# A change to a kernel

A Trainium2 kernel in Tile. Each change is traced through the code before it is run; then its result is given, and at the end why.

## The inputs

From the reference program:

~~~python
D_MODEL = 1024
BATCH = 1
SEQ = 512
DEPTH = 2
N_A_LAYERS = DEPTH // 2
N_B_LAYERS = DEPTH - N_A_LAYERS
N_DENSE_FFN = (DEPTH + 1) // 2
N_MOE_FFN = DEPTH // 2
S5_GROUP = 16
S5_GROUPS = D_MODEL // S5_GROUP
S5_STATE = 64
S5_DT_MIN = 1e-3
S5_DT_MAX = 1e-1
MLA_HEADS = 8
QK_NOPE = 128
QK_ROPE = 64
V_DIM = 128
Q_LORA = 256
KV_LORA = 128
ROPE_THETA = 10000.0
Q_BLOCK = 128
FFN_DIM = 2816
N_EXPERTS = 8
TOP_K = 2
EXPERT_DIM = 3584
ROUTE_BLOCK = 128
ALPHA = (2.0 * DEPTH) ** 0.25
BETA = (8.0 * DEPTH) ** -0.25
LN_EPS = 1e-5
RMS_EPS = 1e-6
kernel_name = 'yoco_s5_mla_moe_deepnorm'
~~~

The reference program's inputs, by name, type and shape:

~~~text
x: float32 [1, 512, 1024]
s5_lam_re: float32 [1, 64, 64]
s5_lam_im: float32 [1, 64, 64]
s5_log_step: float32 [1, 64]
s5_b_re: float32 [1, 64, 64, 16]
s5_b_im: float32 [1, 64, 64, 16]
s5_c_re: float32 [1, 64, 16, 64]
s5_c_im: float32 [1, 64, 16, 64]
s5_d: float32 [1, 1024]
s5_w_glu: float32 [1, 1024, 2048]
mla_q_w_a: float32 [1, 1024, 256]
mla_q_norm: float32 [1, 256]
mla_q_w_b: float32 [1, 256, 1536]
mla_o_w: float32 [1, 1024, 1024]
kv_w_a: float32 [1024, 192]
kv_norm: float32 [128]
kv_w_b: float32 [128, 2048]
ffn_w_in: float32 [1, 1024, 5632]
ffn_w_out: float32 [1, 2816, 1024]
moe_router: float32 [1, 1024, 8]
moe_w_in: float32 [1, 8, 1024, 7168]
moe_w_out: float32 [1, 8, 3584, 1024]
ln_g: float32 [2, 2, 1024]
ln_b: float32 [2, 2, 1024]
~~~

## The kernel

This version passes the check below. Parts that the changes do not touch are left out, as marked.

~~~python
import math
from contextlib import ExitStack
import concourse.bass as bass
import concourse.tile as tile
from concourse import mybir
F = mybir.dt.float32
R = mybir.dt.float32r
H = mybir.dt.float16
I32 = mybir.dt.int32
AF = mybir.ActivationFunctionType
OP = mybir.AluOpType
AX = mybir.AxisListType
D = 1024
KD = 8
SEQ = 512
TT = 4
G, NP, GC = 64, 64, 16
L = 8
NJ = SEQ // L
FFN = 2816
NF = FFN // 128
HEADS = 8
NE = 8
ED = 3584
# ... lines 25 to 30 stand in the diff
LAST = RANKS[-1]
TAIL = 10
WAIT = 4
LNE = 400
STEPS = [s.split() for s in "S0,m0 S1,Q0 m1,Q1,S2,m2 r0,e0 Q2,S3,m3 e1,Q3,,r2 n2 n3".split(",")]
MOE = [rc for ph in PLAN for rc in sorted(((r, c) for c in range(NCH) for r in ph),
       key=lambda rc: ((rc[1] + 0.5) * (1 - TAIL / NCH if ph == PLAN[-1] and rc[0] != LAST else 1), -rc[1]))]
# ... lines 38 to 46 left out
MLA_ORDER = "O0 R0 s0 s0 O1 R1 s1 s0 s1 O2 R2 s2 s1 s2 T0 O3 R3 s3 s2 s3 p0 T1 s3 g0 a0 T2 a1 A0 T3 a2 A1 r0 a3 q0 A2 r1 v0 q1 v1 t0 A3 r2 v2 t1 q2 r3 k0 v3 t2 q3 t3"
GLU_ORDER = "M0 c2 E0 s0 M1 M2 E1 s1 s0 s1 s0 s1 T0 E2 s2 s2 T1 M3 E3 s2 s3 s3 s3 a0 T2 T3 a1 b0 c4 c3 b1"
# ... lines 49 to 57 left out
class Stream:
# ... lines 59 to 62 left out
    def load(self, upto, alloc=None):
        while self.loaded < min(upto, len(self.chunks)):
            i = self.loaded
            dst = alloc() if alloc else self.k.big.tile([128, 2048], F, name="raw", tag="r8", bufs=6)
# ... lines 67 to 71 left out
    def convert(self, upto, alloc=None, scale=None):
        nc = self.k.nc
        while self.split < min(upto, len(self.chunks)):
# ... lines 75 to 96 left out
    def get(self, i, ahead=True):
        self.convert(i + (2 if ahead else 1))
        self.load(i + (4 if ahead else 3))
        return self.out.pop(i)
class Kernel:
# ... lines 102 to 106 left out
    def pool(self, name, side, **kw):
        p = self.tc.alloc_tile_pool(name=name, bufs=1, side=side, **kw)
        self.pools.append(p)
        return p
    def close(self):
        for p in reversed(self.pools):
            if not p._released:
                p.release()
# ... lines 115 to 117 left out
    def consts(self):
        nc = self.nc
        p = self.cp = self.pool("consts", "left")
        jp = p.tile([128, 128], I32, name="jp")
        nc.gpsimd.iota(jp, pattern=[[1, 128]], base=0, channel_multiplier=-1)
        self.ident = p.tile([128, 128], F, name="ident")
        nc.vector.tensor_scalar(self.ident, jp, 0.0, None, op0=OP.is_equal)
        self.identr = p.tile([128, 128], R, name="identr")
        nc.vector.tensor_scalar(self.identr, jp, 0.0, None, op0=OP.is_equal)
        self.identh = p.tile([128, 128], H, name="identh")
        nc.vector.tensor_scalar(self.identh, jp, 0.0, None, op0=OP.is_equal)
        self.maskr = p.tile([128, 128], R, name="maskr")
        nc.vector.tensor_scalar(self.maskr, jp, 0.0, NEG, op0=OP.is_gt, op1=OP.mult)
        self.before = p.tile([128, 128], H, name="before")
        nc.vector.tensor_scalar(self.before, jp, 0.0, None, op0=OP.is_gt)
        self.ones = p.tile([128, 128], H, name="ones")
        nc.vector.memset(self.ones, 1.0)
        self.sm = self.pool("small", "left")
    def small(self, shape, name, dtype=F, bufs=4):
        return self.sm.tile(shape, dtype, name=name, tag=name, bufs=bufs)
    def rsqrt(self, vs, mul, add):
        V = self.nc.vector
# ... lines 140 to 143 left out
        for v, h, y, t in w:
            V.tensor_scalar(y.bitcast(I32), h.bitcast(I32), -0.5, RSQRT, op0=OP.mult, op1=OP.add)
        for _ in range(3):
# ... lines 147 to 164 left out
    def ln(self, x, sums, t=None, by=1.0):
        V = self.nc.vector
        m = self.ln_sq(x, sums)
        if t is not None:
# ... lines 169 to 171 left out
        if t is None:
# ... lines 173 to 176 left out
        if t is None:
# ... lines 178 to 181 left out
    def ln_sq(self, x, sums):
        nc = self.nc
        V = nc.vector
# ... lines 185 to 187 left out
        else:
            V.tensor_reduce(nm, sums, axis=AX.X, op=OP.add)
# ... lines 190 to 193 left out
    def ln_norm(self, ms, by=1.0):
        nc = self.nc
        rs = self.rsqrt([ss for _, _, ss in ms], 1.0 / D, 1e-5 * by * by)
        nbs = [self.small([128, 1], "ln_nb") for _ in ms]
        for (x, nm, ss), r, nb in zip(ms, rs, nbs):
            nc.vector.tensor_mul(nb, nm, r)
        for (x, nm, ss), r, nb in zip(ms, rs, nbs):
            nc.scalar.activation(x, x, AF.Identity, scale=r, bias=nb)
# ... lines 202 to 220 left out
    def warm(self, n):
        p = self.bank("warm").rearrange("p (a b) -> p a b", a=4)
        for _ in range(n):
            self.nc.tensor.matmul(p, self.identr, self.identr[:, None].to_broadcast([128, 4, 128]), start=True, stop=True)
    def mm3(self, out, lh, ll, rh, rl, first, last, **kw):
        mm = self.nc.tensor.matmul
        mm(out, lh, rh, start=first, stop=False, **kw)
        mm(out, lh, rl, start=False, stop=False, **kw)
        mm(out, ll, rh, start=False, stop=last, **kw)
# ... lines 230 to 234 left out
    def glu_mms(self, acc, tt, kp, w):
        ts = slice(tt * 128, (tt + 1) * 128)
        for j in range(2):
            k = 2 * kp + j
            o = k % 4 * 512
            self.mm3(acc, self.xh[:, k, ts], self.xl[:, k, ts], w[0][:, o:o + 512], w[1][:, o:o + 512], k == 0, k == KD - 1)
    def glu_quarter(self, q, st, before=None):
        acc = [self.bank("glu") for _ in range(TT)]
# ... lines 243 to 251 left out
    def glu_last(self, st):
        ws = [st.out.pop(i) for i in (6, 7)]
        first = {}
        ln, acc = {}, {}
        room = self.slot("room", F)
# ... lines 257 to 287 left out
    def ffn_chunks(self):
        w = self.A["ffn_w_in"][0].rearrange("(k p) (v f) -> p k v f", p=128, v=2)
        c = []
        for f in range(NF):
            c.append([(w[:, :, v, f * 128:(f + 1) * 128], v * 1024, (v + 1) * 1024,
                       lambda d: d.rearrange("p (k f) -> p k f", k=KD)) for v in range(2)])
# ... lines 294 to 300 left out
    def ffn_f(self, f, w, t0, t1):
# ... lines 302 to 305 left out
        for v, p in enumerate((pg, pu)):
            for k in range(KD):
                c = slice(v * 1024 + k * 128, v * 1024 + (k + 1) * 128)
                self.mm3(p, wh[:, c], wl[:, c], self.xh[:, k, t0:t1], self.xl[:, k, t0:t1], k == 0, k == KD - 1)
# ... lines 310 to 312 left out
        if f // 2 not in self.h:
            h = self.slot("ffh", low=f >= 16).rearrange("p (f a t) -> p f a t", a=2, f=4)
# ... lines 315 to 319 left out
    def wf(self):
        w = self.wp.tile([128, 2, 2048], H, name="wf", tag="wf", bufs=2)
        return w[:, 0], w[:, 1]
    def slot(self, name, dtype=H, low=False):
        shape = [128, 4096 if dtype == H else 2048]
        if low:
            return self.sl.tile(shape, dtype, name=name, tag="s8", bufs=2)
        return self.sp.tile(shape, dtype, name=name, tag="s8", bufs=9)
    def pair(self):
        w = self.slot("wp")
        return w[:, :2048], w[:, 2048:]
    def ffn_out(self, st, ahead):
        nchunk = NF // 2
        acc = [[self.bank() for _ in range(2)] for _ in range(TT)]
        for c in range(nchunk - 2):
# ... lines 335 to 338 left out
            ahead(c)
# ... lines 340 to 351 left out
    def residual(self, tt, acc, t=None):
# ... lines 353 to 377 left out
    def mla_setup(self):
        nc = self.nc
        mp = self.mp = self.pool("mla", "left")
# ... lines 381 to 389 left out
    def mla_room(self):
        self.ch, self.cl = (t.rearrange("p (k t) -> p k t", k=4) for t in self.pair())
        self.qa = [t.rearrange("p (k t) -> p k t", k=4) for t in self.pair()]
        self.nt = self.slot("nt", F)
        self.rq = [self.slot("rq", F, low=True) for _ in range(2)]
    def mla_a(self, tt, wa):
# ... lines 396 to 398 left out
        for k in range(KD):
            for c0, c1, n, base in ((0, 192, 192, 0), (192, 448, 256, 768)):
                wh, wl = wa[k // 4]
                o = base + (k % 4) * n
                self.mm3(p[:, c0:c1], self.xh[:, k, ts], self.xl[:, k, ts], wh[:, o:o + n], wl[:, o:o + n],
                         k == 0 and c0 == 0, k == KD - 1, skip_group_check=True)
# ... lines 405 to 424 left out
    def mla_a2(self, tt, n4):
# ... lines 426 to 432 left out
        nc.vector.tensor_sub(self.cl[:, :, ts], pv, self.ch[:, :, ts])
    def mla_rope_q(self, tt, w):
# ... lines 435 to 438 left out
        for k in range(2):
            self.mm3(p, self.ch[:, k, ts], self.cl[:, k, ts], wh[:, k * 512:(k + 1) * 512],
                     wl[:, k * 512:(k + 1) * 512], k == 0, k == 1)
        r = self.rq[tt % 2]
        q4, t2 = (r[:, i * 512:(i + 1) * 512].rearrange("p (h v n) -> p h v n", h=HEADS, v=2) for i in range(2))
# ... lines 444 to 448 left out
        nc.vector.tensor_mul(t2, sw, sin)
        nc.vector.tensor_mul(q4, p4, cos)
        P.tensor_add(q4, q4, t2)
    def mla_rope_s(self, tt):
        nc = self.nc
        r = self.rq[tt % 2]
        qs = r[:, 1024:1536].bitcast(H).rearrange("p (h v n) -> p h v n", h=HEADS, v=2)
# ... lines 456 to 458 left out
    def mla_rope_t(self, tt):
        nc = self.nc
        ts = slice(tt * 128, (tt + 1) * 128)
        for hf in range(2):
            pt = self.ps.tile([128, 512], H, name="ps", tag="ps", bufs=8)
            qs = self.rq[tt % 2][:, 1024:1536].bitcast(H)
# ... lines 465 to 468 left out
    def mla_v(self, tt, w):
        nc = self.nc
        ts = slice(tt * 128, (tt + 1) * 128)
        for hg in range(2):
# ... lines 473 to 475 left out
            self.mm3(p, self.ch[:, 2, ts], self.cl[:, 2, ts], w[0][:, hs], w[1][:, hs], True, True)
            self.parts(vh[:, tt], vl[:, tt], p, 1.0 / WS)
    def mla_qk(self, h, wq, wk):
        nc = self.nc
        out = self.slot("qk")[:, :2048].rearrange("p (a t) -> p a t", a=4)
        p = [self.bank() for _ in range(2)]
        for k in range(2):
            s = slice(k * 1024 + h * 128, k * 1024 + (h + 1) * 128)
            self.mm3(p[0], wq[0][:, s], wq[1][:, s], self.ch[:, k], self.cl[:, k], k == 0, k == 1)
        s = slice(h * 128, h * 128 + 128)
        self.mm3(p[1], wk[0][:, s], wk[1][:, s], self.ch[:, 2], self.cl[:, 2], True, True)
# ... lines 487 to 492 left out
    def mla_scores(self, h, qb, qk):
# ... lines 494 to 502 left out
        mm(p[:, :n], qa, self.cl[:, 3, :n], start=False, stop=True)
        return p
    def mla_soft(self, qb, p):
# ... lines 506 to 508 left out
        nc.vector.tensor_reduce(nm, p[:, :n], axis=AX.X, op=OP.max, negate=True)
# ... lines 510 to 551 left out
    def mla(self, st):
        nc = self.nc
        c0 = self.c_mla
        X = self.X
        ln, acc, n4, w = {}, {}, {}, {}
        self.tp.release()
# ... lines 558 to 571 left out
        room = [self.slot("room", F)]
# ... lines 573 to 592 left out
        def val(tt):
            if not self.v:
                for hg in range(2):
                    t = self.slot("v1") if hg else self.big.tile([128, 4096], H, name="v0", tag="r8", bufs=6)
# ... lines 597 to 613 left out
        pt = self.slot("pt", low=True)
        self.pt = [pt[:, :2048], pt[:, 2048:]]
        del pt
        ep = self.pool("softmax", "left")
# ... lines 618 to 621 left out
        part = {}
        def out_part(tt, c):
            if tt not in part:
                part[tt] = [self.bank() for _ in range(2)]
            self.out_mms(part[tt], (self.xh[:, 2 * c:2 * c + 2], self.xl[:, 2 * c:2 * c + 2]), tt, wo[c], c == 0, c == 3)
        for h in range(HEADS + 1):
            if h == HEADS:
                qk = self.qa = self.ch = self.cl = None
# ... lines 630 to 645 left out
            for qb in range(TT):
                if h < HEADS:
                    p = self.mla_scores(h, qb, qk)
                if h:
                    low = self.mla_pt(qb)
                soft = [m for m in soft if next(m)]
                if h:
                    low()
# ... lines 654 to 670 left out
        ep.release()
        wo.append(st.out.pop(c0 + 9))
        self.route_setup()
        room = self.slot("room", F)[:, :D]
# ... lines 675 to 694 left out
        wo.clear()
        self.route_l(2)
        self.route_t(3)
        self.route_l(3)
        self.route_x(3)
        self.dump("x3", X)
    def route_setup(self):
# ... lines 702 to 708 stand in the diff
        if tt == 0:
            self.nc.sync.dma_start(self.XD[SEQ:], self.X[:, 0])
    def route_t(self, tt):
        nc = self.nc
        x = self.X[:, tt]
        xt = self.x3t[:, tt % 2]
        for hf in range(2):
# ... lines 716 to 724 left out
    def route_l(self, tt):
        nc = self.nc
        if self.lg is None:
# ... lines 728 to 730 left out
        for k in range(KD):
            nc.tensor.matmul(lg[:, tt * NE:(tt + 1) * NE], xt[:, k], self.wr[:, k], start=k == 0, stop=k == KD - 1)
    def route_x(self, tt):
        nc = self.nc
        x = self.X[:, tt]
        nc.scalar.activation(self.xfh[:, tt], x, AF.Copy, scale=XS)
        nc.vector.scalar_tensor_tensor(self.xfl[:, tt], x, XS, self.xfh[:, tt], op0=OP.mult, op1=OP.subtract)
    def route(self, lg):
        nc = self.nc
        p = self.rp
        V = nc.vector
        bc = lambda a, s: a.to_broadcast(s)
# ... lines 743 to 751 stand in the diff
        def t2(name, n=TT):
            return p.tile([128, n], F, name=name)
        ev = self.iof[:, :NE]
        em = p.tile([128, NE], F, name="em")
        V.tensor_scalar(em, ev, -64.0, None, op0=OP.add)
        emb = bc(em[:, None, :], s3)
        lt = t3("lt")
        V.tensor_copy(lt, lg[:, :TT * NE].rearrange("p (t e) -> p t e", t=TT))
        m0, m1, l2 = t2("f0"), t2("f1"), t3("l2")
        M = p.tile(s3, H, name="M")
        V.tensor_reduce(m0, lt, axis=AX.X, op=OP.max)
        V.tensor_tensor(l2, lt, bc(m0[:, :, None], s3), op=OP.is_equal)
        V.scalar_tensor_tensor(l2, l2, -3.0e38, lt, op0=OP.mult, op1=OP.add)
        V.tensor_reduce(m1, l2, axis=AX.X, op=OP.max)
        V.tensor_tensor(M, lt, bc(m1[:, :, None], s3), op=OP.is_ge)
        mc = p.tile([128, TT + 1, NE], H, name="mc")
        with nc.allow_low_precision("small integers"):
            V.tensor_reduce(mc[:, TT], M.rearrange("p t e -> p e t"), axis=AX.X, op=OP.add)
        pc = self.bank()
        nc.tensor.matmul(pc[:, 0:NE], self.ones, mc[:, TT], start=True, stop=True)
# ... lines 772 to 777 left out
        s88 = [128, NE, NE]
        key = t2("key", NE)
        V.scalar_tensor_tensor(key, pc[:, :NE], 8.0, ev, op0=OP.mult, op1=OP.subtract)
        gt = p.tile(s88, F, name="gt")
        V.tensor_tensor(gt, bc(key[:, None, :], s88), bc(key[:, :, None], s88), op=OP.is_gt)
        rk = t2("rk", NE)
        V.tensor_reduce(rk, gt, axis=AX.X, op=OP.add)
        rh = p.tile(s88, F, name="rh")
        V.tensor_tensor(rh, bc(rk[:, None, :], s88), bc(ev[:, :, None], s88), op=OP.is_equal)
        tmp = p.tile(s88, F, name="tmp88")
        V.tensor_mul(tmp, rh, bc(ev[:, None, :], s88))
        ordf = t2("ordf", NE)
        V.tensor_reduce(ordf, tmp, axis=AX.X, op=OP.add)
        self.order = p.tile([128, NE], I32, name="order")
        V.tensor_copy(self.order, ordf)
        pm = t3("pm")
        V.scalar_tensor_tensor(pm, pp[:, :TT * NE].rearrange("p (t e) -> p t e", t=TT), 1.0, M, op0=OP.add, op1=OP.mult)
        self.pr = p.tile([128, TT, NE], F, name="pr")
        s4 = [128, TT, NE, NE]
        t4 = p.tile(s4, F, name="t4")
# ... lines 798 to 823 stand in the diff
            self.gs = p.tile([128, 2 * NE], F, name="gs")
            yield
            m, oh = [], []
            cur = lt
            for i in range(2):
                mi = t2(f"m{i}")
                V.tensor_reduce(mi, cur, axis=AX.X, op=OP.max)
                eq = t3(f"eq{i}")
                V.tensor_tensor(eq, cur, bc(mi[:, :, None], s3), op=OP.is_equal)
                V.tensor_mul(eq, eq, emb)
                ix = t2(f"ix{i}")
                V.tensor_reduce(ix, eq, axis=AX.X, op=OP.min)
                o = t3(f"oh{i}")
                V.tensor_tensor(o, emb, bc(ix[:, :, None], s3), op=OP.is_equal)
# ... lines 838 to 840 left out
                if i == 0:
                    cur = t3("lb")
                    V.scalar_tensor_tensor(cur, o, -3.0e38, lt, op0=OP.mult, op1=OP.add)
            d = t2("gd")
            V.tensor_sub(d, m[1], m[0])
            e = t2("ge")
            nc.scalar.activation(e, d, AF.Exp)
            g = [t2("g0"), t2("g1")]
# ... lines 849 to 852 left out
            t = t3("tg")
            self.G = t3("Gd")
            V.tensor_mul(self.G, oh[0], bc(g[0][:, :, None], s3))
            V.tensor_mul(t, oh[1], bc(g[1][:, :, None], s3))
            V.tensor_add(self.G, self.G, t)
            aux = self.aux = p.tile([128, TT, NE, 5], H, name="aux")
# ... lines 859 to 861 left out
            V.tensor_mul(t4, bc(rh[:, None], s4), bc(self.G[:, :, None, :], s4))
            V.tensor_reduce(t, t4, axis=AX.X, op=OP.add)
# ... lines 864 to 870 left out
            free = p.tile([128, 2], F, name="free")
            nc.gpsimd.iota(free[:, 0:1], pattern=[[1, 1]], base=SEQ, channel_multiplier=1,
                           allow_small_or_imprecise_dtypes=True)
            V.tensor_scalar(free[:, 1:2], free[:, 0:1], -1.0, None, op0=OP.mult)
            yield
            self.free = free
        return keep, late
# ... lines 878 to 884 stand in the diff
        yield
        wt = self.hp.tile([128, 3], F, name="wt", tag="wt", bufs=2)
        for s0 in range(0, cap, 128):
            n = min(128, cap - s0)
            ps = self.gbank()
            for tt in range(TT):
                nc.tensor.matmul(ps[:n, :5], sel[:, tt, s0:s0 + n], self.aux[:, tt, r], start=tt == 0, stop=tt == TT - 1)
            j = 2 * r + (s0 > 0)
            w = wt[:n]
            V.tensor_scalar(w[:, 0:1], ps[:n, 1:2], self.free[:n, 1:2], self.free[:n, 0:1], op0=OP.mult, op1=OP.add)
            V.tensor_add(w[:, 1:2], w[:, 0:1], ps[:n, 0:1])
            V.tensor_reduce(w[:, 2:3], ps[:n, 2:5], axis=AX.X, op=OP.add)
            V.tensor_copy(self.at[:n, j:j + 1], w[:, 1:2])
# ... lines 898 to 911 stand in the diff
        yield
        t = self.xep.tile([128, 2 * KD * max(CAPS)], H, name="xe", tag="xe", bufs=4)[:, :2 * KD * cap]
        t = t.rearrange("p (a k s) -> p a k s", a=2, k=KD)
        n = min(512 // cap, 4)
        for part, x in enumerate((self.xfh, self.xfl)):
            for k0 in range(0, KD, n):
                k1 = min(k0 + n, KD)
                p = self.gbank()
                for k in range(k0, k1):
                    for tt in range(TT):
                        nc.tensor.matmul(p[:, (k - k0) * cap:(k - k0 + 1) * cap], x[:, tt, k * 128:(k + 1) * 128],
                                         sel[:, tt, :cap], start=tt == 0, stop=tt == TT - 1)
                pv = p[:, :(k1 - k0) * cap].rearrange("p (k s) -> p k s", s=cap)
                if share and (part + k0 // n) % 2:
                    nc.vector.tensor_copy(t[:, part, k0:k1], pv)
                else:
                    nc.scalar.activation(t[:, part, k0:k1], pv, AF.Copy)
                if k1 == KD and part:
                    self.xe[r] = (t[:, 0], t[:, 1])
# ... lines 931 to 937 stand in the diff
        while self.nload < min(upto, 3 * NE * NCH):
# ... lines 939 to 952 stand in the diff
        if i >= NE * NCH:
            return
        raw = self.mraw.pop((i, part))
        if part == 0:
            w = self.wp.tile([128, 2, 2, KD * CH], H, name="wi", tag="wf", bufs=2)
            w = [w[:, 0], w[:, 1]]
            w += [self.op.tile([128, 2 * D], H, name=n, tag=n, bufs=3) for n in ("woh", "wol")]
# ... lines 960 to 962 left out
        nc.scalar.activation(hi, raw, AF.Copy, scale=WS)
        self.mlo.append((3 * i + part, lo, raw, hi))
    def moe_lo(self):
        if self.mlo:
            n, lo, raw, hi = self.mlo.pop(0)
            self.nc.vector.scalar_tensor_tensor(lo, raw, WS, hi, op0=OP.mult, op1=OP.subtract)
            self.moe_load(n + 7)
# ... lines 970 to 976 stand in the diff
        for v in range(2):
            for k in range(KD):
                s = slice(k * CH + ft * 128, k * CH + (ft + 1) * 128)
                self.mm3(p[:, v * cap:(v + 1) * cap], wih[:, v, s], wil[:, v, s], xh[:, k], xl[:, k],
                         k == 0, k == KD - 1)
        sg = self.hp.tile([128, max(CAPS)], F, name="hs", tag="hs", bufs=3)[:, :cap]
        h = self.hp.tile([128, max(CAPS)], F, name="hf", tag="hf", bufs=3)[:, :cap]
        nc.scalar.activation(sg, p[:, :cap], AF.Silu, scale=1.0 / (WS * XS))
        nc.vector.scalar_tensor_tensor(h, p[:, cap:2 * cap], HS / (WS * XS), sg, op0=OP.mult, op1=OP.mult)
        hh = self.hp.tile([128, max(CAPS)], H, name="hh", tag="hh", bufs=5)[:, :cap]
        hl = self.hp.tile([128, max(CAPS)], H, name="hl", tag="hl", bufs=5)[:, :cap]
        nc.vector.tensor_copy(hh, h)
        nc.vector.tensor_sub(hl, h, hh)
# ... lines 990 to 996 stand in the diff
            n = 2 if direct else 3
            self.y[r] = self.py.tile([128, n, 512], F, name=f"y{n}", tag=f"y{n}", bufs=1)
        y = self.y[r]
        for ft in range(2):
            hh, hl = self.mh.pop((i, ft))
            first, last = c == 0 and ft == 0, c == NCH - 1 and ft == 1
            if direct:
                for hf in range(2):
                    s = slice(ft * D + hf * 512, ft * D + (hf + 1) * 512)
                    self.mm3(y[:cap, hf], hh, hl, woh[:, s], wol[:, s], first, last)
                continue
            for dt in range(KD):
                b, o = divmod(dt, 3)
                s = slice(ft * D + dt * 128, ft * D + (dt + 1) * 128)
# ... lines 1011 to 1023 stand in the diff
            for hf in range(2):
                nc.scalar.activation(yr[:cap, hf * 512:(hf + 1) * 512], y[:cap, hf], AF.Identity,
                                     scale=self.gs[:cap, 2 * r:2 * r + 1])
            self.moe_add(r, 0, yr)
            return
        ys = self.hp.tile([128, 3, 512], F, name="ys", tag="ys", bufs=1)
        for b in range(3):
            n = (2 if b == 2 else 3) * cap
            nc.scalar.activation(ys[:, b, :n], y[:, b, :n], AF.Copy)
# ... lines 1033 to 1039 stand in the diff
            yr = self.hp.tile([128, D], F, name="yr", tag="yr", bufs=2)
            for hf in range(2):
                p = self.gbank()
                for i in range(4):
                    b, o = divmod(hf * 4 + i, 3)
                    nc.tensor.transpose(p[:n, i * 128:(i + 1) * 128], ys[:, b, o * cap + s0:o * cap + s0 + n], self.ident)
                j = 2 * r + (s0 > 0)
                nc.scalar.activation(yr[:n, hf * 512:(hf + 1) * 512], p[:n], AF.Identity, scale=self.gs[:n, j:j + 1])
                if hf:
                    self.moe_add(r, s0, yr)
                yield
# ... lines 1051 to 1058 stand in the diff
        v = self.va = self.xep.tile([128, KD * max(CAPS)], F, name="va", tag="xe", bufs=4)[:cap, :D]
        nc.gpsimd.indirect_dma_start(out=v, out_offset=None, in_=self.XD,
                                     in_offset=bass.IndirectOffsetOnAxis(ap=self.at[:cap, 2 * LAST:2 * LAST + 1], axis=0))
        nc.gpsimd.tensor_scalar(v, v, ALPHA, None, op0=OP.mult)
        sums, nm, ss, nb, sc = (self.hp.tile([128, TT], F, name="sum_" + n) for n in "abcde")
        self.sums = ss
        for _ in range(WAIT):
            yield
        def norm(tt, cut):
            if cut:
                nc.scalar.activation(acc[tt], acc[tt], AF.Identity, scale=sc[:, tt:tt + 1], bias=nb[:, tt:tt + 1])
            else:
                nc.gpsimd.tensor_scalar(acc[tt], acc[tt], sc[:, tt:tt + 1], nb[:, tt:tt + 1], op0=OP.mult, op1=OP.add)
# ... lines 1072 to 1081 left out
        def root(t0):
            c = slice(t0, t0 + 2)
            rs, = self.rsqrt([ss[:, c]], 1.0 / D, 1e-5)
            V.tensor_mul(nb[:, c], nm[:, c], rs)
# ... lines 1086 to 1088 left out
            end(tt, 0)
        self.ends = [lambda: end(2, LNE), lambda: end(3, LNE)]
        for step in STEPS:
            for f, tt in step:
                {"S": first, "m": mean, "Q": second, "r": root, "e": early, "n": lambda t: norm(t, 1)}[f](int(tt))
            yield
    def moe(self, late):
# ... lines 1096 to 1102 stand in the diff
                pass
        for part in range(3):
            self.moe_conv(0, part)
            self.moe_lo()
# ... lines 1107 to 1113 stand in the diff
        steps = [2 * (NCH * len(ph) - 1) for ph in PLAN]
        done = [0] * len(PLAN)
        at = [0] * len(PLAN)
        rows = []
        def fill(i, ft):
            p = phase[min(i, tot - 1)]
            for _ in range(2 if i > others else ft):
                if rows and next(rows[0], True) is True:
                    rows.pop(0)
            at[p] += 1
            if p == len(PLAN) - 1 and (rows or i <= others + 1):
                at[p] -= 1
                return
            if p == len(PLAN) - 1:
                steps[p] = pieces[p]
            while work[p] and done[p] * steps[p] < pieces[p] * at[p]:
                done[p] += 1
# ... lines 1131 to 1138 stand in the diff
                rows.append(self.where(RANKS[0]))
            if i < tot:
                self.moe_conv(i + 1, 1)
                self.moe_lo()
                self.moe_in(i, 0)
                self.moe_conv(i + 1, 2)
                self.moe_lo()
# ... lines 1146 to 1153 left out
            if i > 0:
                self.moe_out(i - 1)
                r, c = MOE[i - 1]
                if c == NCH - 1 and r != LAST:
                    self.moe_y(r)
                    if r in self.ys:
                        rows.append(self.moe_rows(r))
                    if r == RANKS[0]:
                        rows += [self.where(q) for q in RANKS[1:]]
        for w in [rows] + work:
            for g in w:
                list(g)
    def finish(self):
# ... lines 1167 to 1173 stand in the diff
        v = self.va
        sums = self.small([128, 2], "res_s")[:cap]
        for hf in range(2):
            c = slice(hf * 512, (hf + 1) * 512)
            V.scalar_tensor_tensor(v[:, c], y[:cap, hf], self.gs[:cap, 2 * LAST:2 * LAST + 1], v[:, c], op0=OP.mult, op1=OP.add,
                                   accum_out=sums[:, hf:hf + 1])
        m = self.ln_sq(v, sums)
        self.ends[0]()
        self.ln_norm([m])
        self.ends[1]()
        self.ln_gb(v)
        nc.gpsimd.indirect_dma_start(out=self.out.rearrange("b s d -> (b s) d"),
                                     out_offset=bass.IndirectOffsetOnAxis(ap=self.at[:cap, 2 * LAST:2 * LAST + 1], axis=0), in_=v, in_offset=None)
        def check(c, ss):
            n = ss.shape[0]
            ok = self.small([128, TT], "ok")[:n, :ss.shape[1]]
            V.tensor_scalar(ok, ss, 3.0e38, None, op0=OP.is_lt)
            V.tensor_scalar(bad[:n, c], ok, -1.0, 1.0, op0=OP.mult, op1=OP.add)
        V.tensor_copy(bad[:, TT + 1:], self.over)
        check(slice(0, TT), self.sums)
        check(slice(TT, TT + 1), m[2])
        ps = self.gbank()
# ... lines 1196 to 1204 stand in the diff
        reg = nc.values_load(flag[0:1, 0:1], min_val=0, max_val=1,
                             skip_runtime_bounds_check_because="the result of a comparison")
        with tc.If(reg > 0):
            p = self.pool("general", "right")
            ps = self.pool("general_ps", None, space=bass.MemoryType.PSUM)
            X = self.X
            xt = p.tile([128, KD, 512], F, name="gxt")
# ... lines 1212 to 1216 left out
            def weights(src, c=slice(0, 512), t=None):
                t = p.tile([128, 512], F, name="gw0", tag="gw0", bufs=2) if t is None else t
                nc.sync.dma_start(t[:, c], src)
                return t
            def tile(name, *shape):
                return p.tile([128, *shape], F, name=name, tag=name, bufs=1)
# ... lines 1223 to 1233 left out
            def norm(rows, layer, which):
# ... lines 1235 to 1237 left out
                for tt in range(TT):
                    sums = self.small([128, 1], "fin_s")
                    V.tensor_reduce(sums, rows[:, tt], axis=AX.X, op=OP.add)
                    list(self.ln(rows[:, tt], sums))
            def gated(w_in, w_out, nf, gate):
                wi = w_in.rearrange("(k p) (v f) -> p k v f", p=128, v=2)
                wo = w_out.rearrange("(f p) d -> p f d", p=128)
                with tc.For_i(0, nf, 1) as f:
                    w = tile("gw", KD, 2, 128)
# ... lines 1247 to 1250 left out
                    b = [bank() for _ in range(2)]
                    for v in range(2):
                        for k in range(KD):
                            mm(b[v], w[:, k, v], xt[:, k], start=k == 0, stop=k == KD - 1)
# ... lines 1255 to 1257 left out
                    for tt in range(TT):
                        for hf in range(2):
# ... lines 1260 to 1262 left out
                            if gate is None:
# ... lines 1264 to 1277 left out
            for c in (slice(0, 512), slice(512, 1024)):
                b = [[bank() for _ in range(TT)] for _ in range(2)]
                for k in range(KD):
                    for v in range(2):
                        w = weights(wg[k // 2, k % 2, :, :, v, c])
                        for tt in range(TT):
                            mm(b[v][tt], xt[:, k, tok(tt)], w, start=k == 0, stop=k == KD - 1)
# ... lines 1285 to 1297 left out
            b = [bank() for _ in range(TT)]
            for k in range(KD):
                w = weights(A["kv_w_a"][k * 128:(k + 1) * 128], slice(0, 192))
                weights(A["mla_q_w_a"][0, k * 128:(k + 1) * 128], slice(192, 448), w)
                for tt in range(TT):
                    mm(b[tt][:, :448], xt[:, k, tok(tt)], w[:, :448], start=k == 0, stop=k == KD - 1)
# ... lines 1304 to 1336 left out
            b = [bank() for _ in range(TT)]
# ... lines 1338 to 1347 left out
            for h in range(HEADS):
# ... lines 1349 to 1364 left out
                for qb in range(TT):
# ... lines 1366 to 1373 left out
                    V.tensor_reduce(nm, e[:, :n], axis=AX.X, op=OP.max, negate=True)
# ... lines 1375 to 1386 left out
            for c in (slice(0, 512), slice(512, 1024)):
                b = [bank() for _ in range(TT)]
                for k in range(KD):
                    w = weights(A["mla_o_w"][0, k * 128:(k + 1) * 128, c])
                    for tt in range(TT):
                        mm(b[tt], xt[:, k, tok(tt)], w, start=k == 0, stop=k == KD - 1)
# ... lines 1393 to 1397 left out
            wr = tile("gwr", KD, NE)
            nc.sync.dma_start(wr, A["moe_router"][0].rearrange("(k p) e -> p k e", p=128))
            lt, eq, oh, G = (tile("gl" + n, TT, NE) for n in "abcd")
            for tt in range(TT):
                b = bank()
                for k in range(KD):
                    mm(b[:, :NE], xt[:, k, tok(tt)], wr[:, k], start=k == 0, stop=k == KD - 1)
                V.tensor_copy(lt[:, tt], b[:, :NE])
            em = tile("gem", NE)
            V.tensor_scalar(em, self.iof[:, :NE], -64.0, None, op0=OP.add)
            s3 = [128, TT, NE]
            emb = em[:, None, :].to_broadcast(s3)
            m, ix, g = ([tile(f"g{n}{i}", TT) for i in range(2)] for n in ("m", "ix", "g"))
            for i in range(2):
                V.tensor_reduce(m[i], lt, axis=AX.X, op=OP.max)
                V.tensor_tensor(eq, lt, m[i][:, :, None].to_broadcast(s3), op=OP.is_equal)
                V.tensor_mul(eq, eq, emb)
                V.tensor_reduce(ix[i], eq, axis=AX.X, op=OP.min)
                if i == 0:
                    V.tensor_tensor(oh, emb, ix[0][:, :, None].to_broadcast(s3), op=OP.is_equal)
# ... lines 1418 to 1423 left out
            V.tensor_mul(G, oh, g[0][:, :, None].to_broadcast(s3))
            V.tensor_tensor(oh, emb, ix[1][:, :, None].to_broadcast(s3), op=OP.is_equal)
            V.tensor_mul(oh, oh, g[1][:, :, None].to_broadcast(s3))
# ... lines 1427 to 1433 left out
            ps.release()
            p.release()
    def s5_loads(self):
# ... lines 1437 to 1450 left out
        self.bz = self.big.tile([128, 2 * 16 * 64 + GC], F, name="s5_bz", tag="r8", bufs=6)
        nc.gpsimd.memset(self.bz, 0.0)
        self.cin = self.big.tile([128, 2048], F, name="cin", tag="r8", bufs=6).rearrange(
# ... lines 1454 to 1460 left out
        for q in range(2):
            t = self.wp.tile([128, 4096], F, name="xj", tag="wf", bufs=2)[:NJ].rearrange("j (t d) -> j t d", t=L)
# ... lines 1463 to 1467 left out
    def s5_params(self):
        nc = self.nc
        V = nc.vector
# ... lines 1471 to 1479 left out
        def expm1(x, nm):
# ... lines 1481 to 1489 left out
            V.tensor_scalar(s.bitcast(I32), n, 127.0, 8388608.0, op0=OP.add, op1=OP.mult)
# ... lines 1491 to 1548 left out
    def s5_phases(self, mag):
        P = self.nc.gpsimd
        t = self.s5_tile("pt", (128, 2, 32))
        c = self.wp2 = self.s5_tile("wp", (128, 9, 4, 32))
# ... lines 1553 to 1573 left out
    def s5_decay(self):
        self.dec = self.big.tile([128, 32, NJ], F, name="dec", tag="r8", bufs=6)
        self.nc.scalar.activation(self.dec, self.m8[:, :, None].to_broadcast([128, 32, NJ]), AF.Copy)
        self.nc.vector.memset(self.dec[:, :, 0:1], 0.0)
    def s5_e(self, eng, h):
        E = self.big.tile([128, 2, 16, NJ], F, name="s5_E", tag="r8", bufs=6)
# ... lines 1580 to 1585 left out
    def power(self, eng, i, h):
        return (self.pwp if eng is self.nc.vector else self.pw)[:, i, :, h * 16:h * 16 + 16]
    def cmul(self, eng, dst, x, cf, g0, g1, conj=False, one=None):
        n = x.shape[3]
        step = min(g1 - g0, 512 // n)
        cr = cf[:, 0, None, :, None]
        ci = cf[:, 2:4] if conj else cf[:, 1:3]
        nm = "s5_ctv" if eng is self.nc.vector else "s5_ctp"
        for g in range(g0, g1, step):
            s = slice(g, g + step)
            sh = [128, 2, step, n]
            if eng is self.nc.vector:
# ... lines 1598 to 1603 left out
            if n >= 64 and eng is self.nc.vector:
# ... lines 1605 to 1608 left out
            eng.tensor_mul(dst[:, :, s], xs, cr[:, :, s].to_broadcast(sh))
# ... lines 1610 to 1612 left out
        return bass.AP(tensor=x.tensor, offset=x.offset + x.ap[1][0], ap=[x.ap[0], [-x.ap[1][0], 2]] + list(x.ap[2:]))
    def s5_u(self):
        nc = self.nc
        xg = self.big.tile([128, 2048], F, name="s5_xg", tag="r8", bufs=6)[:NJ]
# ... lines 1617 to 1632 left out
    def s5_a(self, eng, h):
        A = self.wp.tile([128, 2, 16, L * GC], F, name="s5_A", tag="wf", bufs=2)
# ... lines 1635 to 1644 left out
        V = nc.vector
# ... lines 1646 to 1675 left out
        V = self.nc.vector
# ... lines 1677 to 1682 left out
        for part in range(2):
# ... lines 1684 to 1686 left out
        V = self.nc.vector
        hs = slice(h * 16, h * 16 + 16)
        dec = self.dec[:, hs].rearrange("p g j -> p (g j)")
        for part in range(2):
# ... lines 1691 to 1697 left out
        for part in range(2):
# ... lines 1699 to 1713 left out
    def s5_dd(self):
        V = self.nc.vector
        p = self.r2
        eye = p.tile([128, 2 * GC], F, name="s5_eye")
        V.tensor_reduce(eye, self.ident.rearrange("p (q c) -> p c q", q=4), axis=AX.X, op=OP.add)
# ... lines 1719 to 1737 left out
    def s5_k(self, h):
# ... lines 1739 to 1741 left out
        K = self.big.tile([128, 2, 4, 128], F, name="s5_K", tag="r8", bufs=6)
        for v in range(2):
            b = self.bank()
            for k in range(4):
# ... lines 1746 to 1749 left out
                own, late = ([[self.bz[:, part * 1024 + pr * 64 + sh:part * 1024 + pr * 64 + sh + 64]
# ... lines 1751 to 1755 left out
                for part in range(2):
                    for w in range(2):
                        mm(o[w][:, GC:], late[w][part], O[w][:, part, :128 - GC], start=False, stop=False,
# ... lines 1759 to 1789 left out
    def s5_xt(self, h):
        t = self.big.tile([128, 2, 4, 512], H, name="xt", tag="r8", bufs=6)
# ... lines 1792 to 1809 left out
    def run(self):
# ... lines 1811 to 1822 left out
        self.wp = self.pool("w", "right")
        self.big = self.pool("big", "left")
        if phases != "moe":
# ... lines 1826 to 1854 left out
            self.r2.release()
# ... lines 1856 to 1875 left out
            self.pt.release()
            self.ps.release()
# ... lines 1878 to 1880 left out
            self.r3.release()
            self.s5_xt(1)
            self.X = self.pool("x", "left").tile([128, TT, D], F, name="X")
            nc.sync.dma_start(self.X, self.A["x"][0].rearrange("(t p) d -> p t d", p=128))
            self.gbp = self.pool("gb", "left")
            self.tp = self.pool("glu_t", "left")
# ... lines 1887 to 1897 left out
            self.r1.release()
            self.load_gb(0, 0, nc.sync)
            self.sl = self.pool("s8_low", "right")
# ... lines 1901 to 1903 left out
            def ahead(kp):
                if kp == 2:
                    st.load(10, lambda: self.slot("raw", F))
                    st.convert(8, alloc=self.pair)
            self.glu_quarter(2, st, ahead)
# ... lines 1909 to 1916 left out
            self.sp.release()
        else:
            self.X = self.pool("x", "left").tile([128, TT, D], F, name="X")
            self.gbp = self.pool("gb", "left")
            self.mp = self.pool("mla", "left")
            self.sl = self.pool("s8_low", "right")
# ... lines 1923 to 1930 left out
                self.route_x(tt)
            self.x3t = None
            self.sp.release()
        if phases == "dense":
            return self.close()
        self.rp = self.pool("route", "left")
        keep, late = self.route(self.lg)
# ... lines 1938 to 1945 stand in the diff
        self.xep = self.pool("xe", "left")
# ... lines 1947 to 1963 stand in the diff
_INS = ['x', 's5_lam_re', 's5_lam_im', 's5_log_step', 's5_b_re', 's5_b_im', 's5_c_re', 's5_c_im',
        's5_d', 's5_w_glu', 'mla_q_w_a', 'mla_q_norm', 'mla_q_w_b', 'mla_o_w', 'kv_w_a', 'kv_norm', 'kv_w_b',
        'ffn_w_in', 'ffn_w_out', 'moe_router', 'moe_w_in', 'moe_w_out', 'ln_g', 'ln_b']
_OUTS = [((1, 512, 1024), 'float32')]
def rope_table():
    import numpy as np
    inv = np.float32(10000.0) ** (-np.arange(0, 64, 2, dtype=np.float32) / np.float32(64))
    ang = np.arange(SEQ, dtype=np.float32)[:, None] * inv[None, :]
    return np.stack([np.cos(ang), -np.sin(ang), np.sin(ang)], axis=1).astype(np.float32)
# ... lines 1973 to 1987 left out
~~~

## The check

Each version is built for the chip and then run in the instruction-level simulator with its race detector on. The run must end, and the outputs must be finite and agree with the reference within bounds. A version can fail by a data race, a semaphore race, a deadlock, NaN or inf, wrong values, a read of memory that it has not written, or a refusal by the build. The simulator fills memory that was never written with NaN and refuses most reads of bytes that still belong to an earlier tile. Tile gives a tile its slot at its first write; tiles of one tag take their slots in the order in which the code first writes them, while other ready work may be reordered; a deadlock over slots is found when the kernel is built.

## Change 1, to the kernel above

~~~diff
--- before.py
+++ after.py
@@ -25,6 +25,7 @@
 CH = 256
 NCH = ED // CH
 CAPS = (168, 152, 144, 136, 132, 128, 124, 120)
+CLOSE = (160, 148, 136, 132, 128, 124, 116, 112)
 PLAN = ((4,), (0, 7), (1, 6), (3,), (2, 5))
 DUE = ((0, 7), (1, 6), (3, 2), (5,), ())
 RANKS = [r for ph in PLAN for r in ph]
@@ -702,7 +703,8 @@
         nc = self.nc
         self.wr = self.mp.tile([128, KD, NE], F, name="wr")
         nc.sync.dma_start(self.wr, self.A["moe_router"][0].rearrange("(k p) e -> p k e", p=128))
-        self.xfh, self.xfl = (self.slot(n, H, low=True).rearrange("p (t d) -> p t d", t=TT) for n in ("xfh", "xfl"))
+        self.xf = [self.slot(n, H, low=True) for n in ("xfh", "xfl")]
+        self.xfh, self.xfl = (t.rearrange("p (t d) -> p t d", t=TT) for t in self.xf)
         self.x3t = self.slot("x3t", F).rearrange("p (b k t) -> p b k t", b=2, k=KD)
     def keep_x(self, tt):
         self.nc.sync.dma_start(self.XD[tt * 128:(tt + 1) * 128], self.X[:, tt])
@@ -743,9 +745,10 @@
         self.iof = p.tile([128, 256], F, name="iof")
         nc.gpsimd.iota(self.iof, pattern=[[1, 256]], base=0, channel_multiplier=0,
                        allow_small_or_imprecise_dtypes=True)
-        self.capb = p.tile([128, NE], F, name="capb")
+        self.capb = p.tile([128, 2, NE], F, name="capb")
         for r in range(NE):
-            V.memset(self.capb[:, r:r + 1], float(CAPS[r]))
+            V.memset(self.capb[:, 0, r:r + 1], float(CAPS[r]))
+            V.memset(self.capb[:, 1, r:r + 1], float(CLOSE[r]))
         s3 = [128, TT, NE]
         def t3(name):
             return p.tile(s3, F, name=name)
@@ -798,26 +801,36 @@
         V.tensor_mul(t4, bc(rh[:, None], s4), bc(pm[:, :, None, :], s4))
         V.tensor_reduce(self.pr, t4, axis=AX.X, op=OP.add)
         cnt = t2("cnt", NE)
+        cr = t2("cr", NE)
+        self.close_fit = p.tile([128, 1], I32, name="close_fit")
+        self.flag = p.tile([128, 1], I32, name="flag")
         def keep():
             V.tensor_copy(cnt, pc[:, :NE])
+        def fit():
+            V.tensor_mul(tmp, rh, bc(pc[:, None, :NE], s88))
+            V.tensor_reduce(cr, tmp, axis=AX.X, op=OP.add)
+            gtc, n = t2("gtc", NE), t2("gtn", 1)
+            V.tensor_tensor(gtc, cr, self.capb[:, 1], op=OP.is_gt)
+            V.tensor_reduce(n, gtc, axis=AX.X, op=OP.add)
+            V.tensor_scalar(self.close_fit, n, 0.0, None, op0=OP.is_equal)
+        self.fit = fit
         def late():
-            tmp2 = p.tile(s88, F, name="tmp88b")
-            V.tensor_mul(tmp2, rh, bc(cnt[:, None, :], s88))
-            cr = t2("cr", NE)
-            V.tensor_reduce(cr, tmp2, axis=AX.X, op=OP.add)
-            V.tensor_tensor(cr, cr, self.capb, op=OP.is_gt)
+            p = self.lp
+            t3 = lambda name: p.tile(s3, F, name=name)
+            t2 = lambda name, n=TT: p.tile([128, n], F, name=name)
+            gtc = t2("gtc2", NE)
+            V.tensor_tensor(gtc, cr, self.capb[:, 0 if self.caps is CAPS else 1], op=OP.is_gt)
             self.over = t2("over", 1)
-            V.tensor_reduce(self.over, cr, axis=AX.X, op=OP.add)
+            V.tensor_reduce(self.over, gtc, axis=AX.X, op=OP.add)
             two = t2("two", 1)
             V.tensor_reduce(two, mc[:, TT], axis=AX.X, op=OP.add)
             V.tensor_scalar(two, two, float(2 * TT), None, op0=OP.is_gt)
             V.tensor_add(self.over, self.over, two)
-            cl = t2("cl", 1)
-            V.tensor_reduce(cl, tmp2[:, LAST], axis=AX.X, op=OP.add)
+            cl = cr[:, LAST:LAST + 1]
             V.tensor_scalar(two, cl, 1.0, None, op0=OP.is_lt)
             V.tensor_add(self.over, self.over, two)
-            self.empty = p.tile([128, CAPS[LAST]], H, name="empty")
-            V.tensor_scalar(self.empty, self.iof[:, :CAPS[LAST]], cl, None, op0=OP.is_ge)
+            self.empty = p.tile([128, self.caps[LAST]], H, name="empty")
+            V.tensor_scalar(self.empty, self.iof[:, :self.caps[LAST]], cl, None, op0=OP.is_ge)
             self.first = t2("first")
             V.tensor_scalar(self.first, self.pr[:, :, LAST], 1.0, None, op0=OP.is_equal)
             self.at = p.tile([128, 2 * NE], I32, name="at")
@@ -878,7 +891,7 @@
     def where(self, r):
         nc = self.nc
         V = nc.vector
-        cap = CAPS[r]
+        cap = self.caps[r]
         sel = self.hp.tile([128, TT, max(CAPS)], H, name="selw", tag="selw", bufs=1)
         for tt in range(TT):
             self.one_hot(nc.gpsimd, r, tt, sel)
@@ -898,14 +911,14 @@
             V.tensor_scalar(self.gs[:n, j:j + 1], w[:, 2:3], (ALPHA if r == LAST else 1.0) / (GS * WS * HS), None, op0=OP.mult)
         yield
     def one_hot(self, eng, r, tt, sel):
-        cap = CAPS[r]
+        cap = self.caps[r]
         eng.tensor_scalar(sel[:, tt, :cap], self.iof[:, 1:cap + 1], self.pr[:, tt, r:r + 1], None, op0=OP.is_equal)
         if r == LAST:
             self.nc.vector.scalar_tensor_tensor(sel[:, tt, :cap], self.empty, self.first[:, tt:tt + 1], sel[:, tt, :cap],
                                                 op0=OP.mult, op1=OP.add)
     def dispatch(self, r, share=False):
         nc = self.nc
-        cap = CAPS[r]
+        cap = self.caps[r]
         sel = self.hp.tile([128, TT, max(CAPS)], H, name="sel", tag="sel", bufs=2)
         for tt in range(TT):
             self.one_hot(nc.vector, r, tt, sel)
@@ -931,7 +944,7 @@
                 yield
     def gbank(self):
         return self.pg.tile([128, 512], F, name="gu", tag="gu", bufs=3)
-    def moe_load(self, upto):
+    def moe_load(self, upto, ahead=False):
         nc = self.nc
         wi = self.A["moe_w_in"][0].rearrange("e (k p) (v f) -> p e k v f", p=128, v=2)
         wo = self.A["moe_w_out"][0].rearrange("e (f p) d -> p e f d", p=128)
@@ -939,14 +952,18 @@
             i, part = divmod(self.nload, 3)
             r, c = MOE[i]
             e = self.ereg[r]
-            t = self.big.tile([128, 2048], F, name="mraw", tag="r8", bufs=6)
+            if ahead:
+                t = self.ahead[part]
+            else:
+                t = self.big.tile([128, 2048], F, name="mraw", tag="r8", bufs=6)
             if part < 2:
                 nc.sync.dma_start(t.rearrange("p (k f) -> p k f", k=KD),
                                   wi[:, bass.ds(e, 1), :, part, c * CH:(c + 1) * CH].rearrange("p o k f -> p (o k) f"))
             else:
                 nc.sync.dma_start(t.rearrange("p (f d) -> p f d", d=D),
                                   wo[:, bass.ds(e, 1), 2 * c:2 * c + 2].rearrange("p o f d -> p (o f) d"))
-            self.mraw[i, part] = t
+            if not ahead:
+                self.mraw[i, part] = t
             self.nload += 1
     def moe_conv(self, i, part):
         nc = self.nc
@@ -970,7 +987,7 @@
     def moe_in(self, i, ft):
         nc = self.nc
         r, c = MOE[i]
-        cap = CAPS[r]
+        cap = self.caps[r]
         wih, wil = self.mw[i][:2]
         xh, xl = self.xe[r]
         p = self.gbank()
@@ -990,7 +1007,7 @@
         self.mh[i, ft] = (hh, hl)
     def moe_out(self, i):
         r, c = MOE[i]
-        cap = CAPS[r]
+        cap = self.caps[r]
         woh, wol = self.mw.pop(i)[2:]
         direct = cap <= 128
         if c == 0:
@@ -1011,13 +1028,13 @@
                 self.mm3(y[:, b, o * cap:(o + 1) * cap], woh[:, s], wol[:, s], hh, hl, first and o == 0, last,
                          skip_group_check=True)
     def moe_add(self, r, s0, yr):
-        n = min(128, CAPS[r] - s0)
+        n = min(128, self.caps[r] - s0)
         j = 2 * r + (s0 > 0)
         self.nc.gpsimd.indirect_dma_start(out=self.XD, out_offset=bass.IndirectOffsetOnAxis(ap=self.at[:n, j:j + 1], axis=0),
                                           in_=yr[:n], in_offset=None, compute_op=OP.add)
     def moe_y(self, r):
         nc = self.nc
-        cap = CAPS[r]
+        cap = self.caps[r]
         y = self.y.pop(r)
         if cap <= 128:
             yr = self.hp.tile([128, D], F, name="yr", tag="yr", bufs=2)
@@ -1033,7 +1050,7 @@
         self.ys[r] = ys
     def moe_rows(self, r):
         nc = self.nc
-        cap = CAPS[r]
+        cap = self.caps[r]
         ys = self.ys.pop(r)
         for s0 in range(0, cap, 128):
             n = min(128, cap - s0)
@@ -1051,8 +1068,8 @@
     def moe_sum(self):
         nc = self.nc
         V = nc.vector
-        cap = CAPS[LAST]
-        acc = [self.slot("acc", F, low=True).rearrange("p (t d) -> p t d", t=2) for _ in range(2)]
+        cap = self.caps[LAST]
+        acc = [t.bitcast(F).rearrange("p (t d) -> p t d", t=2) for t in self.xf]
         acc = [a[:, t] for a in acc for t in range(2)]
         for tt in range(TT):
             nc.gpsimd.dma_start(acc[tt], self.XD[tt * 128:(tt + 1) * 128])
@@ -1096,7 +1113,8 @@
         nc = self.nc
         tot = len(MOE)
         self.mraw, self.mw, self.mh, self.ys, self.mlo, self.y = {}, {}, {}, {}, [], {}
-        self.nload = 0
+        self.nload = 2
+        self.mraw = {(0, part): self.ahead[part] for part in range(2)}
         self.moe_load(6)
         for r in PLAN[0]:
             for _ in self.dispatch(r, True):
@@ -1107,7 +1125,7 @@
         self.moe_conv(1, 0)
         work = [[g for r in due for g in [self.dispatch(r)]] for due in DUE]
         work[-1].append(self.moe_sum())
-        pieces = [sum(1 + 2 * -(-KD // min(512 // CAPS[r], 4)) for r in due) for due in DUE]
+        pieces = [sum(1 + 2 * -(-KD // min(512 // self.caps[r], 4)) for r in due) for due in DUE]
         pieces[-1] = 21
         others = max(i for i in range(tot) if MOE[i][0] != LAST)
         phase = [p for p, ph in enumerate(PLAN) for _ in range(NCH * len(ph))]
@@ -1131,8 +1149,6 @@
                 if next(work[p][0], True) is True:
                     work[p].pop(0)
                     done[p] -= 1
-            if p == len(DUE) - 2 and not any(work[:-1]):
-                self.xfh = self.xfl = None
         for i in range(tot + 1):
             if i == NCH:
                 rows.append(late())
@@ -1167,7 +1183,7 @@
         nc = self.nc
         V = nc.vector
         p = self.hp
-        cap = CAPS[LAST]
+        cap = self.caps[LAST]
         bad = p.tile([128, TT + 2], H, name="bad")
         V.memset(bad, 0.0)
         y = self.y.pop(LAST)
@@ -1196,9 +1212,7 @@
         nc.tensor.matmul(ps[:, :TT + 2], self.ones, bad, start=True, stop=True)
         nb = p.tile([128, 1], F, name="nb")
         V.tensor_reduce(nb, ps[:, :TT + 2], axis=AX.X, op=OP.add)
-        flag = self.rp.tile([128, 1], I32, name="flag")
-        V.tensor_scalar(flag, nb, 0.0, None, op0=OP.is_gt)
-        return flag
+        V.tensor_scalar(self.flag, nb, 0.0, None, op0=OP.is_gt)
     def general(self, flag):
         nc, tc, A = self.nc, self.tc, self.A
         V, mm = nc.vector, nc.tensor.matmul
@@ -1938,8 +1952,25 @@
         self.ereg = [nc.values_load(self.order[0:1, r:r + 1], engines=[mybir.EngineType.SP], min_val=0, max_val=NE - 1,
                                     skip_runtime_bounds_check_because="a sum of at most one index under 8")
                      for r in range(NE)]
-        keep()
+        self.ahead = [self.X[:, 2 * i:2 * i + 2].rearrange("p t d -> p (t d)") for i in range(2)]
+        self.nload = 0
+        self.moe_load(2, True)
+        self.fit()
+        close = nc.values_load(self.close_fit[0:1, 0:1], min_val=0, max_val=1,
+                               skip_runtime_bounds_check_because="the result of a comparison")
         self.ps.release()
+        with tc.If(close > 0) as cmp:
+            self.experts(CLOSE, late)
+        with cmp.Else():
+            self.experts(CAPS, late)
+        self.xf = self.xfh = self.xfl = None
+        self.sl.release()
+        self.wp.release()
+        self.general(self.flag)
+        self.close()
+    def experts(self, caps, late):
+        self.caps = caps
+        self.lp = self.pool("route2", "left")
         self.hp = self.pool("moe_h", "right")
         self.pg = self.pool("psG", None, space=bass.MemoryType.PSUM)
         self.py = self.pool("psY", None, space=bass.MemoryType.PSUM)
@@ -1947,17 +1978,14 @@
         self.xe = {}
         self.op = self.pool("moe_out", "left")
         self.moe(late)
-        flag = self.finish()
+        self.finish()
         self.va = None
         self.hp.release()
-        self.sl.release()
         self.op.release()
         self.xep.release()
         self.py.release()
         self.pg.release()
-        self.wp.release()
-        self.general(flag)
-        self.close()
+        self.lp.release()
 def body(tc, A, out, dev=None):
     with tc.manual_schedule():
         Kernel(tc, A, out, dev).run()
~~~

### Trace

1. Hunks in order.
   - Constants: `CLOSE` is added, a second capacity table of eight ranks.
   - `route_setup`: `self.xf` keeps the two s8 tiles behind `xfh` and `xfl`.
   - `route`: `capb` grows to [128, 2, 8]; `cr`, `close_fit` and `flag` are made in `rp`; `fit()` is new; `late()` takes its tiles from `self.lp` and sizes `empty` by `self.caps`.
   - `where`, `one_hot`, `dispatch`, `moe_in`, `moe_out`, `moe_add`, `moe_y`, `moe_rows`, `finish`: `cap` comes from `self.caps`.
   - `moe_load`: with `ahead`, destinations are `self.ahead[part]`, halves of X.
   - `moe_sum`: `acc` is `self.xf` bitcast to F in place of two new s8 tiles.
   - `moe`: starts at `nload = 2`, with two `mraw` entries in X; the clearing of `xfh`/`xfl` is removed.
   - `run`: `keep()` is dropped, `fit()` and a register load are added, and `experts` is traced twice under `tc.If`/`Else`.

2. `fit()`. `V.tensor_mul(tmp, rh, bc(pc[:, None, :NE], s88))` has one PSUM tensor input, which VectorE permits. `tmp` was last read by the `ordf` reduce and `rh` is already written. `cr` [128, 8] is the count per rank. `self.fit()` stands before `self.ps.release()`, so `pc` is still held. Nothing printed reads `cnt` any more: `late` used it for `tmp88b`, now gone. This part is sound.

3. Preload into X. `self.X[:, 2 * i:2 * i + 2]` is 2 x 1024 fp32 = 2048 per partition, the size of an `mraw` tile. Does anything in the MoE still need X? `acc` is reloaded from `XD`, `va` is gathered from `XD`, and `xfh`/`xfl` were made earlier by `route_x`. The DMA's overwrite has tracked readers of X ahead of it. In `moe`, `moe_load(6)` then fills items 2 to 5, four r8 slots out of six; `moe_lo` with n = 0 asks for `moe_load(7)`, a fifth. Before the change six were in use at that point, so slots suffice.

4. `acc` over `xf`. [128, 4096] H is 8192 bytes per partition, so bitcast F gives 2048 and `t=2` gives d = 1024. The `gpsimd.dma_start(acc[tt], ...)` writes over `xfh`/`xfl`, which `dispatch` reads on TensorE. `work[-1]` holds only `moe_sum`, since `DUE[-1]` is empty, and its turn comes in phase 4 after the dispatches of phases 0 to 3 were traced; the write waits for those tracked reads. Only one branch executes, so the other branch's dispatch never meets the overwritten bytes.

5. Pool order. On the left, `lp`, `xep`, `op` are opened and `op`, `xep`, `lp` released. On the right, `hp` lies above `sl` and `wp` and goes first. For PSUM, `pg` then `py` open and `py` then `pg` close. `general` reads `self.iof` and `self.flag`, both in `rp`, which stays open. No stack violation is visible.

6. The new capacities against code that branches on capacity. `RANKS` from `PLAN` is [4, 0, 7, 1, 6, 3, 2, 5], so `RANKS[0]` = 4 and `LAST` = 5. `CAPS[4]` = 132, `CLOSE[4]` = 128. `moe_out` tests `direct = cap <= 128`: rank 4 is not direct with `CAPS` and is direct with `CLOSE`. PSUM: tags are `gu` 3 banks, `y2` 2, `y3` 3, together 8. With `CLOSE` the `y2` users in order are ranks 4, 7, 6, 5, each popped before the next starts, so banks still fit.

7. What does the direct path of `moe_y` need? It evacuates at once: `nc.scalar.activation(yr[:cap, ...], y[:cap, hf], AF.Identity, scale=self.gs[:cap, 2 * r:2 * r + 1])` followed by `self.moe_add(r, 0, yr)`, which takes its row indices from `self.at[:n, j:j + 1]`. For rank 4 these are column 8 of `gs` and of `at`. Who writes them? Only `where(4)`: `V.tensor_copy(self.at[:n, j:j + 1], w[:, 1:2])` and `V.tensor_scalar(self.gs[:n, j:j + 1], ...)`. The creation lines `self.at = p.tile(...)` and `self.gs = p.tile(...)` stand directly before `late`'s first `yield`, with no memset between.

8. Trace order near the end of phase 0. Phase 0 holds only rank 4, so `MOE[0]` to `MOE[13]` are (4, 0) to (4, 13), NCH = 14. For i = 0 to 13 `rows` is empty. At i = 14, `rows.append(late())` and `rows.append(self.where(RANKS[0]))` run. In the same iteration, `moe_in(14, 0)` and the fills run, then `moe_out(13)`; there r = 4, c = 13 = NCH - 1 and r != LAST, so `self.moe_y(4)` is called.

9. Could the fills of iteration 14 have already driven `where(4)` through its writes? `fill` advances `rows[0]` `ft` times while `i <= others`; 14 is far below `others`. The calls to `fill` are in left-out lines. `late` has six yields (the one in its loop over `i` runs twice), so it needs one `next` to its first yield, five more to the one after `free`, and a seventh to be exhausted and popped. `where` then needs one to its yield before `wt` and one more to reach the column writes. That is nine advances in iteration 14. With `ft` 0 and 1 there is one advance, so only `late`'s first part has been traced, the part that names `gs` and `at`. Even values 1 and 2 would give three.

10. How did the old code stay clear? With cap 132 `moe_y` took the other path: it copied to `ys` by `AF.Copy` with no scale, and `rows.append(self.moe_rows(r))` put the use of `gs` behind `late` and `where(4)` in the same list. With `CLOSE` rank 4 never enters `self.ys`, so that queueing is bypassed. The activation for rank 4 thus reads `gs[:128, 8:9]` before anything writes it, and the accumulate DMA reads `at[:128, 8:9]` likewise. Dependency tracking cannot help, since the write is traced after the read and becomes the later access.

11. Remaining places. Direct rank 7 ends in phase 1, after `where(7)` was queued and advanced over many trips, as ranks 6 and 5 do later. With `CAPS` in the Else branch rank 4 keeps 132 and the old order holds. `pieces` follows `self.caps`, and 512 // 128 = 4 is legal.

12. Weighing. The unwritten `gs` and `at` columns follow from fixed trace order, so every schedule has them whenever the `CLOSE` branch is built or taken. If the builder objects to a read of a tile with no slot, it does so whatever the data; otherwise the simulator meets the unwritten columns as a scale and an index. The one way out is routing counts exceeding `CLOSE` with no build-time objection, so that only Else runs. The forecast is a read of memory never written.

Verdict before the run: it reads memory that it has not written, or goes out of bounds (chance of passing: 6 in 100).

### Result

The version was refused by the build.

~~~text
AssertionError: tensor_scalar partition size mismatch: AP[0] has 128 partitions, AP[1] has 124 partitions
  line 1963, in run: self.experts(CLOSE, late)
  line 1981, in experts: self.finish()
  line 1196, in finish: m = self.ln_sq(v, sums)
  line 188, in ln_sq: V.tensor_scalar(nm, sums[:, 0:1], sums[:, 1:2], -1.0 / D, op0=OP.add, op1=OP.mult)
~~~

## Trying a fix

The message gives `AP[0]`, the output `nm`, 128 partitions and `AP[1]`, `sums[:, 0:1]`, 124. `finish` cuts `sums` with `[:cap]`, and `cap` is now `self.caps[LAST]`. `PLAN` ends in rank 5, so `LAST` is 5: `CAPS[5]` is 128, but `CLOSE[5]` is 124. The making of `nm` is left out; it is likely a full [128, 1] tile, like `nb` in `ln_norm`. The `CLOSE` line set this off. A repair must give the last rank 128 rows; the table is the one printed place that covers `nm`, `nb` and the left-out lines together. A second capacity slip stands there: `CLOSE[4]` = 128 makes rank 4 direct, so `moe_y` uses `gs` and `at` before `where(4)` writes them, as step 10 holds. It must stay above 128, so it takes 132.

~~~diff
--- before.py
+++ after.py
@@ -26,5 +26,5 @@
 NCH = ED // CH
 CAPS = (168, 152, 144, 136, 132, 128, 124, 120)
-CLOSE = (160, 148, 136, 132, 128, 124, 116, 112)
+CLOSE = (160, 148, 136, 132, 132, 128, 116, 112)
 PLAN = ((4,), (0, 7), (1, 6), (3,), (2, 5))
 DUE = ((0, 7), (1, 6), (3, 2), (5,), ())
~~~

With 128 rows for rank 5, every operand of the last norm has 128 partitions. With 132 for rank 4, ranks 5, 6 and 7 alone are direct in both tables, so the order of `ys`, `where` and the PSUM tags is the same in both branches. The capacities stay within those of `CAPS`. What remains open is the part the build had not reached: the second tracing under `Else`, the release of `lp`, the tiles shared across branches and the space for `lp`. Chance of passing: 69 in 100.

The patched version passed the check.

The run confirms that the patched version passes the check; it was not run on a chip. The patch cures the fault for the check, but ranks 4 and 5 keep their `CAPS` sizes. Neither "must" holds: slicing `nm`, `nb` and the helpers' other full tiles to the rows of `x`, and draining `rows` before `moe_y(4)`, are other routes, which were not run. The message gives the height of `nm`, 128, though its making is left out; the timing of `where(4)` rests on left-out lines. Nothing printed shows which branch the simulated routing took. No run tested 132 alone.

## Why change 1 failed

The rule comes from the message: in this `tensor_scalar`, operands must have equal partition counts.

The `[:cap]` slice in `finish` and the same LN helpers stood in the kernel before the change. They were protected by `CAPS[5] = 128`, which makes `[:cap]` the full tile. Keeping that height for the last rank in the table is one cure; making the helpers follow the height of `x` is another.

On a chip. The build refuses this version, so no program exists and nothing reaches a chip.

The trace in hindsight. No step carried `CLOSE[5] = 124` into `finish`. Step 6 wrote `LAST` = 5 but tested the new capacities only against `cap <= 128`; step 11, headed "Remaining places", added only the order of the direct ranks, the `Else` branch and `pieces`. Neither followed the `[:cap]` slices into the LN helpers. The printed code shows the gap: `ln_norm` makes `nb` with 128 partitions and runs `nc.vector.tensor_mul(nb, nm, r)`. `check`, by contrast, slices `ok` to `[:n, ...]`.

Steps 7 to 10 describe a second concern about rank 4. The build traced `moe_y(4)` without objection and stopped in `finish`, so the outcome of that order was never run, and the `fill` calls that set its timing are left out. The patched version has `CLOSE[4]` = 132, which keeps rank 4 on the `moe_rows` path, so it lacks that order; its pass does not show whether the order would have failed.

Step 12 ranked the read first, although tracing `finish` refuses before any simulation. Its "one way out", counts that exceed `CLOSE` so that only Else runs, was no way out for this version: both branches are traced, so the refusal comes whatever the routing counts.

To carry over. When a new table gives smaller row counts, carry each entry through every `[:cap]` slice into shared helpers, and check whether those helpers' own tiles are sliced to the same partition count. Builder shape checks come before any simulated read.
